# A change to a kernel

A Trainium2 kernel in Tile for eight cores. Each change is traced through the code before it is run; then its result is given, and at the end why.

## The inputs

From the reference program:

~~~python
D_MODEL = 1024
BATCH = 1
SEQ = 256
DEPTH = 2
CHUNK = 64
N_META = 16
Q_BLOCK = 128
EPS = 1e-6
ROPE_THETA = 10000.0
RET_HEADS = 4
RET_QK_DIM = 128
RET_V_DIM = 128
RET_QK_W = RET_HEADS * RET_QK_DIM
RET_WIDTH = RET_HEADS * RET_V_DIM
MLA_HEADS = 4
MLA_NOPE = 128
MLA_ROPE = 64
MLA_V = 128
MLA_Q_RANK = 256
MLA_KV_RANK = 128
MLA_WIDTH = MLA_HEADS * MLA_V
MIX_WIDTH = RET_WIDTH + MLA_WIDTH
IN_SIZES = (RET_QK_W, RET_QK_W, RET_WIDTH, RET_WIDTH, MLA_Q_RANK, MLA_KV_RANK, MLA_ROPE)
D_IN = sum(IN_SIZES)
IN_SPLITS = tuple(int(s) for s in np.cumsum(IN_SIZES)[:-1])
D_FF = 3584
N_EXPERTS = 8
TOP_K = 2
N_DENSE = (DEPTH + 1) // 2
N_MOE = DEPTH // 2
kernel_name = "hybrid_retention_mla_moe_chunk_causal"
_drawn_inputs = setup_float32
def setup_float32(seed: int = 0) -> dict:
    key = jax.random.key(0)
    ks = jax.random.split(key, 24)
    f32 = jnp.float32
    def nrm(k, shape, fan_in):
        return jax.random.normal(k, shape, f32) * (fan_in ** -0.5)
    def gain(k, shape):
        return 1.0 + 0.02 * jax.random.normal(k, shape, f32)
    return {
        "x": jax.random.normal(ks[0], (BATCH, SEQ, D_MODEL), f32),
        "meta_tokens": jax.random.normal(ks[1], (N_META, D_MODEL), f32),
        "attn_norm": gain(ks[2], (DEPTH, D_MODEL)),
        "w_in": nrm(ks[3], (DEPTH, D_MODEL, D_IN), D_MODEL),
        "q_norm": gain(ks[4], (DEPTH, MLA_Q_RANK)),
        "w_uq": nrm(ks[5], (DEPTH, MLA_Q_RANK, MLA_HEADS * (MLA_NOPE + MLA_ROPE)), MLA_Q_RANK),
        "kv_norm": gain(ks[6], (DEPTH, MLA_KV_RANK)),
        "w_ukv": nrm(ks[7], (DEPTH, MLA_KV_RANK, MLA_HEADS * (MLA_NOPE + MLA_V)), MLA_KV_RANK),
        "ret_out_gain": gain(ks[8], (DEPTH, RET_WIDTH)),
        "mla_out_gain": gain(ks[9], (DEPTH, MLA_WIDTH)),
        "w_out": nrm(ks[10], (DEPTH, MIX_WIDTH, D_MODEL), MIX_WIDTH),
        "ffn_norm": gain(ks[11], (DEPTH, D_MODEL)),
        "dense_w_gate": nrm(ks[12], (N_DENSE, D_MODEL, D_FF), D_MODEL),
        "dense_w_up": nrm(ks[13], (N_DENSE, D_MODEL, D_FF), D_MODEL),
        "dense_w_down": nrm(ks[14], (N_DENSE, D_FF, D_MODEL), D_FF),
        "router_w": nrm(ks[15], (N_MOE, D_MODEL, N_EXPERTS), D_MODEL),
        "moe_w_gate": nrm(ks[16], (N_MOE, N_EXPERTS, D_MODEL, D_FF), D_MODEL),
        "moe_w_up": nrm(ks[17], (N_MOE, N_EXPERTS, D_MODEL, D_FF), D_MODEL),
        "moe_w_down": nrm(ks[18], (N_MOE, N_EXPERTS, D_FF, D_MODEL), D_FF),
        "final_norm": gain(ks[19], (D_MODEL,)),
    }
def setup_float32(seed=0):
    import zlib
    import numpy as np
    out = dict(_drawn_inputs(seed))
    spreads = {}
    factors = {'ret_out_gain': 4.641, 'final_norm': 8.163, 'q_norm': 3.572, 'ffn_norm': 3.396}
    for name, (base, spread) in spreads.items():
        noise = np.random.default_rng([zlib.crc32(name.encode()), seed]).standard_normal(out[name].shape)
        drawn = base * np.exp(spread * noise) if base else spread * noise
        out[name] = __import__('jax').numpy.asarray(drawn.astype(out[name].dtype))
    for name, factor in factors.items():
        out[name] = (out[name] * factor).astype(out[name].dtype)
    return out
def setup_inputs():
    return {k: jnp.asarray(v).astype(jnp.bfloat16) for k, v in setup_float32(0).items()}
~~~

## The kernel

This version passes the check below. Parts that the changes do not touch are left out, as marked.

~~~python
import numpy as np
from concourse import mybir
import concourse.bass as bass
G8 = [list(range(8))]
AX = ("core_a", "core_b", "hbm")
BF, F16, F32 = mybir.dt.bfloat16, mybir.dt.float16, mybir.dt.float32
OP = mybir.AluOpType
AF = mybir.ActivationFunctionType
T = 272
NT = 256
EPS = 1e-6
CAP = 96
SLOTS = (80, 96)
TT3 = [(0, 80), (80, 96), (176, 96)]
def input_shard_spec():
    return {
        "w_out": (None, None, AX),
        "dense_w_gate": (None, None, AX),
        "dense_w_up": (None, None, AX),
        "dense_w_down": (None, AX, None),
        "moe_w_gate": (None, AX, None, None),
        "moe_w_up": (None, AX, None, None),
        "moe_w_down": (None, AX, None, None),
    }
def _chunk(p):
    return 0 if p < 16 else 1 + (p - 16) // 64
def _tables():
    pos = np.arange(T, dtype=np.float64)
# ... lines 29 to 61 left out
def math_log1p(x):
    return float(np.log1p(np.float64(x)))
def kernel(tc, ins, outs):
    nc = tc.nc
    V, S, P, PE, SY = nc.vector, nc.scalar, nc.gpsimd, nc.tensor, nc.sync
# ... lines 67 to 80 left out
    for s in range(8):
        t2_np[s, :, s] = 1
        t2_np[s, :, 8:8 + CAP] = np.arange(CAP)[None] - 4096.0
        t2_np[s, :, 104:232] = (pp[:, None] // 4 == pp[None] // 4) / 1024.0
        t2_np[s, :, 232:360] = tri.reshape(128, 256).view(np.float32)
# ... lines 86 to 93 left out
    id_d = nc.inline_tensor(np.eye(128, dtype=np.float16), name="id_tab")
    pid = nc.partition_id()
    h4 = pid % 4
    typ = pid // 4
    ndep = mybir.DependencyInfo(mybir.DependencyClass.Sync, mybir.DependencyReason.DATA)
    odep = mybir.DependencyInfo(mybir.DependencyClass.NoSync, mybir.DependencyReason.SCHED_ONLY)
    def after(d, *prev):
        for q in prev:
            tc.add_manual_dep(d.ins, q.ins.name, odep, reason="order")
        return d
    from contextlib import ExitStack
    with ExitStack() as es:
        wp = es.enter_context(tc.sbuf_pool(name="w", bufs=1))
        cp = es.enter_context(tc.sbuf_pool(name="c", bufs=1))
        bp = es.enter_context(tc.sbuf_pool(name="b", bufs=1))
        psp = es.enter_context(tc.psum_pool(name="ps", bufs=1))
        accp = es.enter_context(tc.psum_pool(name="acc", bufs=1))
        def ps(shape, dt=F32):
            return psp.tile(shape, dt, name="mm", tag="mm", bufs=6, padded_shape=None)
        def big(dt=F16, shape=(128, 8, T)):
            return bp.tile(list(shape), dt, name="big", tag="big", bufs=3)
        def t32(shape=(128, T)):
            return bp.tile(list(shape), F32, name="t32", tag="t32", bufs=6)
        def t16(shape=(128, T), dt=F16):
            return bp.tile(list(shape), dt, name="t16", tag="t16", bufs=8)
        CH = 24576
        base = 4 * CH
        w_in = [wp.tile([128, 4096], BF, name="win0", offset=base),
                wp.tile([128, 4096], BF, name="win1", offset=base + 32768)]
        wgu = wp.tile([128, 8, 896], BF, name="wgu", offset=base + 8192)
        wdn = wp.tile([128, 4, 1024], BF, name="wdn", offset=base + 24576)
        wo = [wp.tile([128, 8, 128], BF, name="wo0", offset=base + 22528),
              wp.tile([128, 8, 128], BF, name="wo1", offset=base + 40960)]
        wuq_r = [wp.tile([128, 2, 192], BF, name="wuq0", offset=base + 43008),
                 wp.tile([128, 2, 192], BF, name="wuq1", offset=base + 43776)]
        wukv_r = [wp.tile([128, 256], BF, name="wukv0", offset=base + 44544),
                  wp.tile([128, 256], BF, name="wukv1", offset=base + 45056)]
        xt = []
        x2 = ins["x"][0]
        for j, (a, n) in enumerate(TT3):
            t = wp.tile([128, 1024], BF, name=f"xt{j}", offset=3 * CH + 2048 * j)
# ... lines 135 to 138 left out
        ad.append(after(S.dma_start(out=xt[2][0:96, :], in_=x2[160:256, :]), ad[-1]))
        growA = cp.tile([16, 128], BF, name="growA")
        after(S.preload_act_table_set("natural_log_exp_and_others"), ad[-1])
        id16 = cp.tile([128, 128], F16, name="id16")
        pd = P.dma_start(out=id16[:], in_=id_d[:, :])
        pd = after(P.dma_start(out=growA[:], in_=ins["attn_norm"].rearrange("l (k p) -> (l k) p", p=128)), pd)
        def wret(l):
            return w_in[l][:].rearrange("p (k j c) -> p k j c", k=8, j=4)
        def wmla(l):
            return w_in[l][:, 0:3584].rearrange("p (k c) -> p k c", k=8)
        t1 = cp.tile([128, 672], F32, name="t1")
        qkpe = cp.tile([128, 2, T], F16, name="qkpe")
        qpe, kpe = qkpe[:, 0, :], qkpe[:, 1, :]
        dec = cp.tile([96, 3, T], F16, name="dec")
        def load_win():
            prev, nxt = list(order), []
            def nx(d):
                prev[:] = [after(d, *prev)]
            for arm in tc.Switch({mybir.EngineType.SP: SY.snap(typ)}, 2):
                prev = list(order)
                for l in range(2):
                    if arm == 0:
                        wr = ins["w_in"][l][:, 0:2048].rearrange("(k p) (j c) -> p k j c", p=128, c=512)
                        o = SY.snap(h4 * 128)
                        for j in (0, 1, 3, 2):
                            for hf in range(2):
                                ks = slice(4 * hf, 4 * hf + 4)
                                nx(SY.dma_start(out=wret(l)[:, ks, j, :], in_=wr[:, ks, j, bass.ds(o, 128)]))
                            if l == 0 and j == 1:
                                nx(SY.dma_start(out=t1[:], in_=t1_d[0, :, :]))
                            if l == 0 and j == 3:
                                nx(SY.dma_start(out=dec[:], in_=dec_d[bass.ds(SY.snap(h4), 1), :, :, :].rearrange("o p a t -> p (o a) t")))
                    else:
                        w = ins["w_in"][l].rearrange("(k p) c -> p k c", p=128)
                        for hf in range(4):
                            nx(SY.dma_start(out=wmla(l)[:, 2 * hf:2 * hf + 2, :], in_=w[:, 2 * hf:2 * hf + 2, 2048:2496]))
                        if l == 0:
                            nx(SY.dma_start(out=t1[:], in_=t1_d[1, :, :]))
# ... lines 177 to 184 left out
        grow = cp.tile([32, 128], BF, name="grow")
# ... lines 186 to 196 left out
        xo = wp.tile([128, 3, 128], BF, name="xo", offset=3 * CH + 6144)
        for j, (a, n) in enumerate(TT3):
            P.tensor_copy(xo[0:n, j, :], xt[j][0:n, bass.ds(ppid, 128)])
        idb = cp.tile([128, 128], BF, name="idb")
        V.tensor_copy(idb[:], id16[:])
        id32 = cp.tile([128, 128], F32, name="id32")
        V.tensor_copy(id32[:], id16[:])
        on8 = cp.tile([128, 128], BF, name="on8")
        V.memset(on8[:], 2.0 ** -8)
        on7 = cp.tile([128, 128], BF, name="on7")
        V.memset(on7[:], 2.0 ** -7)
        onc = cp.tile([128, 1], BF, name="onc")
        V.memset(onc[:], 1.0)
        oneps = cp.tile([8, 128], BF, name="oneps")
        V.memset(oneps[:], 2.0 ** -10)
        wz = on7[:].unsqueeze(1).to_broadcast([128, 4, 128])
        neg1 = cp.tile([1, 128], BF, name="neg1")
        V.memset(neg1[:], -1.0)
        pos1 = cp.tile([1, 128], BF, name="pos1")
        V.memset(pos1[:], 1.0)
        on16 = cp.tile([128, 1], F16, name="on16")
        V.memset(on16[:], 1.0)
        acc = [accp.tile([128, 512], F32, name=f"acc{i}") for i in range(2)]
        pend = []
        def mm(*a, **k):
            d = PE.matmul(*a, **k)
            if pend:
                after(d, pend[0])
                pend.clear()
            return d
        def warm(n, prev=None):
            for _ in range(n):
                d = PE.matmul(acc[1][:], on8[:], wz, start=True, stop=True, skip_group_check=True)
                if prev is not None:
                    after(d, prev)
                prev = d
            pend[:] = [prev]
            return prev
        def fill(n, prev):
            p = warm(n, prev)
            return p
        rs8 = [cp.tile([8, 2, T], BF, name=f"rs8{i}") for i in range(3)]
        V.memset(rs8[0][:], 0.0)
        epst = cp.tile([128, 2], F32, name="epst")
# ... lines 241 to 243 left out
        gcA = cp.tile([128, 16], F32, name="gcA")
# ... lines 245 to 249 left out
        sst = cp.tile([128, 4], F32, name="sst")
        sqj = wp.tile([128, 1024], F16, name="sqj", offset=3 * CH + 6912)
# ... lines 252 to 263 left out
        gc = cp.tile([128, 32], F32, name="gc")
        ghalf = cp.tile([128, 2], F32, name="ghalf")
        hown = cp.tile([128, T], F32, name="hown")
        hgo = cp.tile([128, T], F32, name="hgo")
        stream = []
        depth = [5]
        def sdma(o, i):
            d = after(SY.dma_start(out=o, in_=i), *order)
            order[:] = [d]
            if len(stream) >= depth[0]:
                tc.add_manual_dep(d.ins, stream[-depth[0]].ins.name, ndep, reason="pace")
            stream.append(d)
# ... lines 276 to 294 left out
        t2 = cp.tile([128, 936], F32, name="t2")
# ... lines 296 to 303 left out
        rw = cp.tile([128, 8], BF, name="rw")
        sdma(rw[:, 0:8], ins["router_w"][0][bass.ds(SY.snap(pid * 128), 128), :])
        fn8 = cp.tile([4, 256], BF, name="fn8")
# ... lines 307 to 310 left out
        WG, WU, WD = {}, {}, {}
        def load_chunk(c):
            o = (c % 6) * CH
            if c == 6:
                WG[6], WU[6], WD[6] = WG[0], WU[0], WD[0]
            else:
                new_chunk(c, o)
            for h in range(8):
                sdma(WG[c][:, h, :], mg[:, h, 512 * c:512 * c + 512])
            for h in range(8):
                sdma(WU[c][:, h, :], mu[:, h, 512 * c:512 * c + 512])
            for h in range(8):
                sdma(WD[c][:, h // 2, 512 * (h % 2):512 * (h % 2) + 512], md[:, 4 * c + h // 2, 512 * (h % 2):512 * (h % 2) + 512])
        def new_chunk(c, o):
            WG[c] = wp.tile([128, 8, 512], BF, name=f"wg{c}", offset=o)
            WU[c] = wp.tile([128, 8, 512], BF, name=f"wu{c}", offset=o + 8192)
            WD[c] = wp.tile([128, 4, 1024], BF, name=f"wd{c}", offset=o + 16384)
        for c in range(3):
            load_chunk(c)
        def rsq(dst, src, eb=0):
            S.activation(dst, src, AF.Ln, bias=epst[0:src.shape[0], eb:eb + 1])
            S.activation(dst, dst, AF.Exp, scale=-0.5)
        def bc(o, i, pat, kind="repeat"):
            with tc.collective(replica_groups=G8, shared_outs=[o], sems=1) as cc:
                (r,) = cc.sems
                inc = cc.remote_dma_broadcast_einops(o, i, remote_sem=r, **{kind: pat})
                cc.wait_inc(r, inc, acquire=[o])
        def rope_to(dst, p, sc, rows=128):
            a, b = t16(), t16()
            V.tensor_tensor(a[:], p[:], cs[:, 0, :], OP.mult)
            V.tensor_tensor(b[:], p[:], cs[:, 1, :], OP.mult)
            q = ps([128, T])
            PE.matmul(q[:], rp[:, 0, :], a[:], start=True, stop=False)
            PE.matmul(q[:], rp[:, 1, :], b[:], start=False, stop=True)
            V.tensor_tensor(dst, q[0:rows, :], sc[0:rows, :], OP.mult)
        def proj(w, hg):
            p = ps([128, T])
            for k in range(8):
                proj.last = mm(p[:], w[:, k, :], hg[:, k, :], start=(k == 0), stop=(k == 7))
            return p
        def rstd_bc(r8, prev=None):
            p = ps([128, T])
            for i in range(2):
                d = PE.matmul(p[:], oneps[:], r8[:, i, :], start=(i == 0), stop=(i == 1))
                if prev is not None:
                    after(d, prev)
            return p
        def head_out(yT, y, q0, l, typ_, extra=None):
            sq = t16(dt=BF)
            S.activation(sq[:, q0:], y[:, q0:], AF.Square)
# ... lines 361 to 371 left out
        wuq = [cp.tile([128, 2, 192], F16, name=f"wuqg{l}") for l in range(2)]
        wukv = [cp.tile([128, 256], F16, name=f"wukvg{l}") for l in range(2)]
        def fold(l, prev=None):
            for j in range(2):
                d = P.tensor_scalar(wuq[l][:, j, :], wuq_r[l][:, j, :], gc[:, 2 * l + j:2 * l + j + 1], None, OP.mult)
                if prev is not None:
                    after(d, prev)
            d = P.tensor_scalar(wukv[l][:], wukv_r[l][:], gc[:, 4 + l:5 + l], None, OP.mult)
            if prev is not None:
                after(d, prev)
        def late_setup():
            gps = ps([128, 32], BF)
            mm_t = PE.transpose(gps[:], grow[:], idb[0:32, 0:32])
            V.tensor_copy(gc[:], gps[:])
            V.tensor_scalar(ghalf[:], gc[:, 6:8], 0.5, None, OP.mult)
            ssp = ps([1, T])
            for j, (a, n) in enumerate(TT3):
                PE.transpose(ssp[:, a:a + n], sst[0:n, j:j + 1], id32[0:n, 0:n])
            V.tensor_copy(rs8[0][0:1, 0, :], ssp[:])
            V.tensor_tensor(rs8[0][0:1, 1, :], ssp[:], rs8[0][0:1, 0, :], OP.subtract)
        def late_hown():
            ops_ = ps([128, T], BF)
            for j, (a, n) in enumerate(TT3):
                PE.transpose(ops_[:, a:a + n], xo[0:n, j, :], idb[0:n, 0:n])
            S.copy(hown[:], ops_[:])
            S.activation(hgo[:], hown[:], AF.Copy, scale=gc[:, 10:11])
        def attention(l, hg, r8, yT, q0):
            with tc.If(pid < 4) as cmp:
                W = wret(l)
# ... lines 401 to 428 left out
                pt = bp.tile([96, 3, T], F16, name="pt", tag="pt", bufs=1)
# ... lines 430 to 444 left out
            with cmp.Else():
                W = wmla(l)
# ... lines 447 to 449 left out
                def cq(j):
                    p = proj(W[:, :, j * 128:(j + 1) * 128], hg)
                    V.tensor_copy(c16q[:, j, :], p[:])
                    S.activation(sqq[:, j, :], p[:], AF.Square)
                    return proj.last
# ... lines 455 to 503 left out
                sc = 192.0 ** -0.5
                qt = TT3 if q0 == 0 else [(16, 128), (144, 128)]
                mx_ = bp.tile([128, 3], BF, name="mxq", tag="mxq", bufs=1)
                mr = ps([1, T], BF)
                for i, (a_, n) in enumerate(qt):
                    ke = 80 if a_ == 0 else (176 if a_ == 16 else T)
                    sp = ps([128, T])
                    mm(sp[0:n, 0:ke], qn[:, a_:a_ + n], kn[:, 0:ke], start=True, stop=False)
                    PE.matmul(sp[0:n, 0:ke], qpe[0:69, a_:a_ + n], kpe[0:69, 0:ke], start=False, stop=True)
                    V.tensor_reduce(mx_[0:n, i:i + 1], sp[0:n, 0:ke], mybir.AxisListType.X, OP.max)
                los = [q0, 80, 144]
                sts = []
# ... lines 516 to 521 left out
                vp = ps([128, 3, 128])
                v = t16((128, 3, 128))
                warm(1, ml)
                for j, (ka, kn_) in enumerate(TT3):
                    mm(vp[0:kn_, j, :], cn[:, ka:ka + kn_], wukv[l][:, 128:256], start=True, stop=True)
                for i, (a_, n) in enumerate(qt):
                    ml = PE.transpose(mr[:, a_:a_ + n], mx_[0:n, i:i + 1], idb[0:n, 0:n])
                warm(1, ml)
                mrow = bp.tile([1, T], BF, name="row16", tag="row16", bufs=1)
                V.tensor_copy(mrow[:, q0:], mr[:, q0:])
                S.copy(v[0:80, 0, :], vp[0:80, 0, :])
                S.copy(v[0:96, 1:3, :], vp[0:96, 1:3, :])
                pt = bp.tile([96, 3, T], F16, name="pt", tag="pt", bufs=1)
                for j, (ka, kn_) in enumerate(TT3):
                    lo = los[j]
                    ml = mm(sts[j][0:kn_, lo:], neg1[:, 0:kn_], mrow[:, lo:], start=False, stop=True)
                    S.activation(pt[0:kn_, j, lo:], sts[j][0:kn_, lo:], AF.Exp, scale=sc)
                y = ps([128, T])
                sm = ps([1, T])
                for j, (ka, kn_) in enumerate(TT3):
                    lo = los[j]
                    sl = mm(sm[:, lo:], on16[0:kn_, :], pt[0:kn_, j, lo:], start=(j == 0), stop=(j == 2))
                pend[:] = [sl]
                for j, (ka, kn_) in enumerate(TT3):
                    lo = los[j]
                    ml = mm(y[:, lo:], v[0:kn_, j, :], pt[0:kn_, j, lo:], start=(j == 0), stop=(j == 2))
                sm2 = bp.tile([1, T], BF, name="row16", tag="row16", bufs=1)
                S.activation(sm2[:, q0:], sm[:, q0:], AF.Square, scale=EPS ** 0.5)
                sq = t16(dt=BF)
                S.activation(sq[:, q0:], y[:, q0:], AF.Square)
                p = ps([128, T])
                mm(p[:, q0:], pos1[:], sm2[:, q0:], start=True, stop=False)
                ml = PE.matmul(p[:, q0:], on7[:], sq[:, q0:], start=False, stop=True)
                ry = t32()
                S.activation(ry[:, q0:], p[:, q0:], AF.Ln)
                S.activation(ry[:, q0:], ry[:, q0:], AF.Exp, scale=-0.5)
                V.scalar_tensor_tensor(yT[:, q0:], y[:, q0:], gc[:, 8 + l:9 + l], ry[:, q0:], OP.mult, OP.mult)
                if l == 0:
                    fold(1)
                warm(10, ml)
                pend.clear()
        blk = {}
        def open_block(outs_, n):
            cm = tc.collective(replica_groups=G8, shared_outs=[o[:] for o in outs_], sems=n)
            blk.update(cm=cm, cc=cm.__enter__(), i=0)
        def close_block():
            blk["cm"].__exit__(None, None, None)
        def xchg(o, i, pat, kind="repeat"):
            cc = blk["cc"]
            sem = cc.sems[blk["i"]]
            blk["i"] += 1
            inc = cc.remote_dma_broadcast_einops(o, i, remote_sem=sem, **{kind: pat})
            cc.wait_inc(sem, inc, acquire=[o])
            return cc.last_trigger
        def layer_attn(l, hg, r8, q0):
            yT = bp.tile([128, T], F16, name="yT", tag="yT", bufs=1)
            attention(l, hg, r8, yT, q0)
            tq = T - q0
            yall = big(shape=(128, 8, tq))
            if l == 0:
                hg1 = wp.tile([128, 8, T], F16, name="hg1", offset=3 * CH)
                rec = wp.tile([128, 8, T], F16, name="reca", offset=3 * CH + 11136)
                hg2 = big()
                open_block([yall, hg1, rs8[1], rec, hg2, rs8[2]], 6)
                r = (hg1, rec, hg2)
            else:
                rec = big(F32, shape=(128, 8, 2, 73))
                open_block([yall, rec], 2)
                r = rec
            ysend = yT[:] if q0 == 0 else yT[:, q0:]
            xchg(yall[:], ysend, "R p f -> S p R f")
            p = ps([128, T])
            for k in range(8):
                wl = mm(p[:, 0:tq], wo[l][:, k, :], yall[:, k, :], start=(k == 0), stop=(k == 7))
            warm(2, wl)
            return p, r
        def send_h(p, gcol, r8, hg):
            pay = bp.tile([128, T], F16, name="pay16", tag="pay16", bufs=1)
            V.scalar_tensor_tensor(pay[:], p[:], gc[:, gcol:gcol + 1], hgo[:], OP.mult, OP.add)
            V.tensor_tensor(hown[:], p[:], hown[:], OP.add)
            xchg(hg[:], pay[:], "R p f -> S p R f")
            sqo = t16(dt=BF)
            S.activation(sqo[:], hown[:], AF.Square)
            sp = ps([1, T])
            warm(5, mm(sp[:], onc[:], sqo[:], start=True, stop=True))
            srow = bp.tile([1, 2, T], BF, name="srow", tag="srow", bufs=1)
            V.tensor_copy(srow[:, 0, :], sp[:])
            V.tensor_tensor(srow[:, 1, :], sp[:], srow[:, 0, :], OP.subtract)
            blk["t"] = xchg(r8[:], srow[:], "R p a f -> S (R p) a f")
            return hg
        warm(4, xlast)
        pend.clear()
        part = wp.tile([128, 8, T], F16, name="part", offset=3 * CH + 17792)
        p, (hg1, rec, hg2) = layer_attn(0, hg0, rs8[0], 0)
        hg = send_h(p, 10, rs8[1], hg1)
        S.activation(hgo[:], hown[:], AF.Copy, scale=gc[:, 13:14])
        act = wp.tile([128, 4, T], F16, name="act", offset=3 * CH + 8960)
        V.memset(act[64:128, 3, :], 0.0)
        def gu(col):
            p = ps([128, T])
            for k in range(8):
                mm(p[:], wgu[:, k, col:col + 128], hg[:, k, :], start=(k == 0), stop=(k == 7))
            return p
        rs = None
        for m in range(4):
            n = 128 if m < 3 else 64
            g = gu(128 * m if m < 3 else 768)
            if rs is None:
                rs = t32()
                rsq(rs[:], rstd_bc(rs8[1])[:])
            m1, t, m2 = t32(), t32(), t32()
            V.tensor_tensor(m1[0:n, :], g[0:n, :], rs[0:n, :], OP.mult)
            ltanh = S.activation(t[0:n, :], m1[0:n, :], AF.Tanh, scale=0.5)
            if m < 3:
                u = gu(384 + 128 * m)
                V.tensor_tensor(m2[:], u[:], rs[:], OP.mult)
            else:
                V.tensor_tensor(m2[0:n, :], g[64:128, :], rs[64:128, :], OP.mult)
            m3 = t32()
            (P if m < 3 else V).tensor_tensor(m3[0:n, :], m1[0:n, :], m2[0:n, :], OP.mult)
            V.scalar_tensor_tensor(act[0:n, m, :], t[0:n, :], 1.0, m3[0:n, :], OP.add, OP.mult)
        after(S.preload_act_table_set("natural_log_exp_and_others"), ltanh)
        dps = [None] * 8
        def down(m, ks):
            if dps[m] is None:
                dps[m] = ps([128, T])
            for k in ks:
                d = PE.matmul(dps[m][:], wdn[:, k, m * 128:(m + 1) * 128], act[:, k, :], start=(k == 0), stop=(k == 3), skip_group_check=True)
            if 3 in ks:
                if m % 2 == 0:
                    V.tensor_scalar(part[:, m, :], dps[m][:], 0.5, None, OP.mult)
                else:
                    S.mul(part[:, m, :], dps[m][:], 0.5)
            return d
        for m in range(4):
            down(m, (0, 1, 2))
        for m in range(4):
            down(m, (3,))
        for m in range(4, 8):
            d = down(m, (0, 1, 2, 3))
        warm(7, d)
        xchg(rec[:], part[:], "R p S f -> S p R f", "rearrange")
        p = ps([128, T])
        for k in range(8):
            wl = mm(p[:], id16[:], rec[:, k, :], start=(k == 0), stop=(k == 7))
        warm(2, wl)
        pin = wl
        hg = send_h(p, 13, rs8[2], hg2)
        close_block()
        depth[0] = 6
        load_chunk(3)
        depth[0] = 7
        load_chunk(4)
        p, rec = layer_attn(1, hg, rs8[2], 16)
        h16 = bp.tile([128, NT], F16, name="h16", tag="h16", bufs=1)
        V.tensor_tensor(h16[:], p[:, 0:NT], hown[:, 16:], OP.add)
        load_chunk(5)
        rwg = cp.tile([128, 8], F16, name="rwg")
        after(V.tensor_scalar(rwg[:], rw[:], gc[:, 11:12], None, OP.mult), pin)
        on1 = cp.tile([128, 1], BF, name="on1")
        V.memset(on1[:], 2.0 ** -10)
        sqo = t16((128, NT), BF)
        S.activation(sqo[:], h16[:], AF.Square)
        pay = bp.tile([128, 2, 73], F32, name="pay", tag="pay", bufs=1)
        hp = ps([128, 2, 128], F16)
        lp = ps([128, 2, 16])
        for tt in range(2):
            PE.transpose(hp[:, tt, :], h16[:, tt * 128:(tt + 1) * 128], id16[:])
            PE.matmul(lp[:, tt, 0:8], h16[:, tt * 128:(tt + 1) * 128], rwg[:], start=True, stop=True)
            rl = PE.matmul(lp[:, tt, 8:9], sqo[:, tt * 128:(tt + 1) * 128], on1[:], start=True, stop=True)
        warm(16, rl)
        S.copy(pay[:, :, 0:64].bitcast(F16), hp[:])
        V.tensor_copy(pay[:, :, 64:73], lp[:, :, 0:9])
        xchg(rec[:], pay[:], "R p a f -> S p R a f")
        close_block()
        ztan = cp.tile([1, 1], F32, name="ztan")
        lg = bp.tile([128, 2, 9], F32, name="lg", tag="lg", bufs=1)
        V.tensor_reduce(lg[:], rec[:, :, :, 64:73].rearrange("p r a e -> p a e r"), mybir.AxisListType.X, OP.add)
        r2 = bp.tile([128, 2], F32, name="r2", tag="r2", bufs=1)
        rsq(r2[:], lg[:, :, 8])
        S.activation(ztan[:], r2[0:1, 0:1], AF.Tanh)
        mx = bp.tile([128, 2, 8], F32, name="mx", tag="mx", bufs=1)
        lo_ = bp.tile([128, 2, 8], F32, name="lo_", tag="lo_", bufs=1)
        own = bp.tile([128, 2], F32, name="own", tag="own", bufs=1)
        V.tensor_tensor(lo_[:], lg[:, :, 0:8], oneh.unsqueeze(1).to_broadcast([128, 2, 8]), OP.mult)
        V.tensor_reduce(own[:], lo_[:], mybir.AxisListType.X, OP.add)
        for tt in range(2):
            V.max(mx[:, tt, :], lg[:, tt, 0:8])
        mk16 = bp.tile([128, 2], F16, name="mk16", tag="mk16", bufs=1)
# ... lines 711 to 715 left out
        pm = bp.tile([128, 2], F32, name="pm", tag="pm", bufs=1)
        V.scalar_tensor_tensor(pm[:], mk16[:], -4096.0, pp_[:], OP.mult, OP.add)
        cnt = ps([1, 1])
        for tt in range(2):
            wl = PE.matmul(cnt[:], mk16[:, tt:tt + 1], on16[:], start=(tt == 0), stop=(tt == 1))
        warm(3, wl)
        armi = cp.tile([1, 1], mybir.dt.int32, name="armi")
        al = V.tensor_scalar(armi[:], cnt[:], float(SLOTS[0]), float(CAP + 1), OP.max, OP.min)
        sel = bp.tile([128, 2, CAP], F16, name="sel", tag="sel", bufs=1)
        for tt in range(2):
            after(V.tensor_scalar(sel[:, tt, :], iot, pm[:, tt:tt + 1], r2[:, tt:tt + 1], OP.is_equal, OP.mult), al)
        gz = bp.tile([128, 2], F32, name="gz", tag="gz", bufs=1)
        gt = bp.tile([128, 2], F32, name="gt", tag="gt", bufs=1)
        fn16 = cp.tile([4, 256], F16, name="fn16")
        hrow = cp.tile([128, 256], F16, name="hrow")
        gfin = cp.tile([128, 256], F32, name="gfin")
        def gates(pin):
            after(V.tensor_scalar(gz[:], own[:], 2.0, None, OP.mult), pin)
            V.tensor_tensor(gz[:], gz[:], mx[:, :, 0], OP.subtract)
            V.tensor_tensor(gz[:], gz[:], mx[:, :, 1], OP.subtract)
            V.tensor_tensor(gz[:], gz[:], r2[:], OP.mult)
            S.activation(gt[:], gz[:], AF.Tanh, scale=0.5)
            V.tensor_scalar(gt[:], gt[:], 0.25, 0.25, OP.mult, OP.add)
            after(V.tensor_copy(fn16[:], fn8[:]), pin)
        def gates2(pin):
            gfp = ps([128, 256])
            after(PE.matmul(gfp[:], sel8, fn16[:], start=True, stop=True), pin)
            V.tensor_copy(gfin[:], gfp[:])
            hp = ps([128, 256])
            for hf in range(2):
                for tt in range(2):
                    for q in range(4):
                        PE.matmul(hp[:, 128 * hf:128 * hf + 128], eq[:, tt, q, :], rec[:, 2 * q + hf, tt, 0:64].bitcast(F16), start=(q == 0 and tt == 0), stop=(q == 3 and tt == 1))
            V.tensor_copy(hrow[:], hp[:])
        engs = [mybir.EngineType.PE, mybir.EngineType.Activation, mybir.EngineType.DVE, mybir.EngineType.SP]
        tc.switch_hint({e: pid // 8 for e in engs}, len(SLOTS) + 1, "moe")
        xg = bp.tile([128, 8, CAP], F16, name="xg", tag="xg", bufs=1)
        for q in range(4):
            xgp = ps([128, 2, CAP])
            for k in range(2):
                for tt in range(2):
                    xl = mm(xgp[:, k, :], rec[:, 2 * q + k, tt, 0:64].bitcast(F16), sel[:, tt, :], start=(tt == 0), stop=(tt == 1))
            if q == 2:
                for k in range(2):
                    S.activation(xg[:, 2 * q + k, :], xgp[:, k, :], AF.Copy, scale=gc[:, 16 + 2 * q + k:17 + 2 * q + k])
            else:
                V.tensor_tensor(xg[:, 2 * q:2 * q + 2, :], xgp[:], gc[:, 16 + 2 * q:18 + 2 * q].unsqueeze(2).to_broadcast([128, 2, CAP]), OP.mult)
        r3 = big(BF, (128, 8, 256))
        fall = big(BF, (128, 8, 256))
        wg1, wu1, wd1 = (w[1][:].rearrange("p k c -> p (k c)") for w in (WG, WU, WD))
        os_ = [wg1[:, 1024 * tt:1024 * tt + 1024] for tt in range(2)]
        def swiglu(gp, n, a2):
            th = bp.tile([128, CAP], F32, name="th", tag="th", bufs=3)
            lt = S.activation(th[:, 0:n], gp[:, 0, :], AF.Tanh, scale=0.5)
            a1 = bp.tile([128, CAP], F32, name="a1", tag="a1", bufs=3)
            V.scalar_tensor_tensor(a1[:, 0:n], th[:, 0:n], 1.0, gp[:, 0, :], OP.add, OP.mult)
            V.tensor_tensor(a2, a1[:, 0:n], gp[:, 1, :], OP.mult)
            return lt
        def gate_up(c, j, gp, x):
            for i, w in enumerate((WG[c], WU[c])):
                for k in range(8):
                    ul = PE.matmul(gp[:, i, :], w[:, k, j * 128:(j + 1) * 128], x(k), start=(k == 0), stop=(k == 7))
            return ul
        gp0 = ps([128, 2, CAP])
        gate_up(0, 0, gp0, lambda k: xg[:, k, :])
        a20 = cp.tile([128, CAP], BF, name="a20")
        swiglu(gp0, CAP, a20[:])
        def moe_fast(N):
            sgT = bp.tile([CAP, 2, 128], BF, name="sgT", tag="sgT", bufs=1)
            selg = bp.tile([128, 2, CAP], F16, name="selg", tag="selg", bufs=1)
            accv = [a[:, 0:4 * N].rearrange("p (m n) -> p m n", m=4) for a in acc]
            oT = wu1[:, 0:8 * CAP].rearrange("p (m n) -> p m n", m=8)
            oN = wu1[:, 1024:2048]
            a2s = {0: a20}
            od = [None, None]
            last = []
            def pin(d):
                if last:
                    after(d, last[0])
                    last.clear()
                return d
            def gu(f):
                c, j = divmod(f, 4)
                gp = ps([128, 2, N])
                for i, w in enumerate((WG[c], WU[c])):
                    for k in range(8):
                        ul = pin(PE.matmul(gp[:, i, :], w[:, k, j * 128:(j + 1) * 128], xg[:, k, 0:N], start=(k == 0), stop=(k == 7)))
                last[:] = [ul]
                a2s[f] = bp.tile([128, CAP], BF, name="a2", tag="a2", bufs=4)
                return ul, swiglu(gp, N, a2s[f][:, 0:N])
            def down(f):
                c, j = divmod(f, 4)
                for m in range(8):
                    d = pin(PE.matmul(accv[m // 4][:, m % 4, :], WD[c][:, j, m * 128:(m + 1) * 128], a2s[f][:, 0:N], start=(f == 0 and m % 4 == 0), stop=(f == 23), skip_group_check=True))
                last[:] = [d]
            def down_t(f):
                for h in range(2):
                    d = pin(PE.matmul(od[h][:], a2s[f][:, 0:N], WD[6][:, f - 24, 512 * h:512 * h + 512], start=False, stop=(f == 27), skip_group_check=True))
                last[:] = [d]
            for f in range(1, 28):
                if f == 6:
                    load_chunk(6)
                if f == 26:
                    od[:] = [ps([N, 512]) for _ in range(2)]
                ul, ltanh = gu(f)
                if f == 3:
                    gates(ul)
                    for tt in range(2):
                        V.tensor_scalar(selg[:, tt, 0:N], iot[:, 0:N], pm[:, tt:tt + 1], gt[:, tt:tt + 1], OP.is_equal, OP.mult)
                if f == 5:
                    gates2(ul)
                    sgp = ps([128, 2, 128], F16)
                    for tt in range(2):
                        after(PE.transpose(sgp[0:N, tt, :], selg[:, tt, 0:N], id16[:]), ul)
                    V.tensor_copy(sgT[0:N], sgp[0:N])
                if 2 <= f < 26:
                    down(f - 2)
                if f == 25:
                    for h in range(2):
                        (V.tensor_copy if h else S.copy)(oT[:, 4 * h:4 * h + 4, 0:N], accv[h])
                if f == 26:
                    for m in range(8):
                        d = pin(PE.matmul(od[m // 4][:, m % 4 * 128:m % 4 * 128 + 128], oT[:, m, 0:N], idb[:], start=(m % 4 == 0), stop=False, skip_group_check=True))
                    last[:] = [d]
                    down_t(24)
            after(S.preload_act_table_set("natural_log_exp_and_others"), ltanh)
            for f in range(25, 28):
                down_t(f)
            last.clear()
            V.tensor_copy(oN[0:N, 0:512], od[0][:])
            S.copy(oN[0:N, 512:1024], od[1][:])
            for hf in range(2):
                for tt in range(2):
                    op = ps([128, 512])
                    PE.matmul(op[:], sgT[0:N, tt, :], oN[0:N, hf * 512:hf * 512 + 512], start=True, stop=True)
                    (V.tensor_copy if (hf + tt) % 2 == 0 else S.copy)(os_[tt][:, hf * 512:(hf + 1) * 512], op[:])
        def moe_slow():
            N = NT
            sel2 = qkpe[:, :, 0:N]
            selg2 = hown[:, 0:256].bitcast(F16).rearrange("p (a n) -> p a n", a=2)
            sgT2 = hgo[:, 0:256].bitcast(BF).rearrange("p (s a t) -> p s a t", s=2, a=2)
            a2b = t1[:, 0:512].bitcast(BF).rearrange("p (j n) -> p j n", j=4)
            xs = [t32((128, 256)) for _ in range(4)]
            xv = [x[:].bitcast(F16).rearrange("p (k n) -> p k n", k=2) for x in xs]
            oacc = [bp.tile([128, 256], F32, name="t16", tag="t16", bufs=8) for _ in range(8)]
            oT2 = wd1[:, 0:2048].rearrange("p (m n) -> p m n", m=8)
            oN2 = wd1[:, 2048:4096].rearrange("p (s c) -> p s c", s=2)
            blocks = [(0, 96), (96, 96), (192, 64)]
            pm2 = bp.tile([128, 2, 3], F32, name="pm2", tag="pm2", bufs=1)
            for i, (b, n) in enumerate(blocks):
                V.tensor_scalar(pm2[:, :, i], pm[:], -float(b), None, OP.add)
            def select(dst, scale):
                for tt in range(2):
                    for i, (b, n) in enumerate(blocks):
                        V.tensor_scalar(dst[:, tt, b:b + n], iot[:, 0:n], pm2[:, tt, i:i + 1], scale[:, tt:tt + 1], OP.is_equal, OP.mult)
            select(sel2, r2)
            for k in range(8):
                xp = ps([128, N])
                for tt in range(2):
                    PE.matmul(xp[:], rec[:, k, tt, 0:64].bitcast(F16), sel2[:, tt, :], start=(tt == 0), stop=(tt == 1))
                V.tensor_scalar(xv[k // 2][:, k % 2, :], xp[:], gc[:, 16 + k:17 + k], None, OP.mult)
            for c in range(7):
                if c == 1:
                    load_chunk(6)
                for j in range(4):
                    gp = ps([128, 2, N])
                    ul = gate_up(c, j, gp, lambda k: xv[k // 2][:, k % 2, :])
                    for b, n in blocks:
                        ltanh = swiglu(gp[:, :, b:b + n], n, a2b[:, j, b:b + n])
                if c == 0:
                    gates(ul)
                    select(selg2, gt)
                if c == 1:
                    gates2(ul)
                    for st in range(2):
                        sgp = ps([128, 2, 128], F16)
                        for tt in range(2):
                            PE.transpose(sgp[:, tt, :], selg2[:, tt, st * 128:st * 128 + 128], id16[:])
                        V.tensor_copy(sgT2[:, st], sgp[:])
                for m in range(8):
                    dp = ps([128, N])
                    for j in range(4):
                        PE.matmul(dp[:], WD[c][:, j, m * 128:(m + 1) * 128], a2b[:, j, :], start=(j == 0), stop=(j == 3))
                    if c == 0:
                        V.tensor_copy(oacc[m][:], dp[:])
                    else:
                        V.tensor_tensor(oacc[m][:] if c < 6 else oT2[:, m, :], dp[:], oacc[m][:], OP.add)
            after(S.preload_act_table_set("natural_log_exp_and_others"), ltanh)
            for st in range(2):
                for h in range(4):
                    otp = ps([128, 2, 128], BF)
                    for m in range(2):
                        PE.transpose(otp[:, m, :], oT2[:, 2 * h + m, st * 128:st * 128 + 128], idb[:])
                    V.tensor_copy(oN2[:, st, 256 * h:256 * h + 256].rearrange("p (m c) -> p m c", m=2), otp[:])
            for hf in range(2):
                for tt in range(2):
                    op = ps([128, 512])
                    for st in range(2):
                        PE.matmul(op[:], sgT2[:, st, tt, :], oN2[:, st, hf * 512:hf * 512 + 512], start=(st == 0), stop=(st == 1))
                    V.tensor_copy(os_[tt][:, hf * 512:(hf + 1) * 512], op[:])
        open_block([r3, fall], 3)
        av = nc.values_load(armi[:], engines=engs, min_val=SLOTS[0], max_val=CAP + 1, skip_runtime_bounds_check_because="clamped to these bounds as it is written")
        so, ss_ = list(order), list(stream)
        for arm in tc.Switch({e: (av - (SLOTS[0] - 15)) // 16 for e in engs}, len(SLOTS) + 1, "moe"):
            order[:], stream[:] = so, ss_
            if arm < len(SLOTS):
                moe_fast(SLOTS[arm])
            else:
                moe_slow()
        hsum = ps([128, 256])
        mm(hsum[:], id16[:], hrow[:], start=True, stop=False, skip_group_check=True)
        for tt in range(2):
            xchg(r3[64 * tt:64 * tt + 64], os_[tt].rearrange("p (q c) -> p q c", q=4), "R (S a) q c -> S (a q) R c", "rearrange")
        for k in range(8):
            mm(hsum[:], idb[:], r3[:, k, :], start=False, stop=(k == 7), skip_group_check=True)
        jk = t32((128, 256))
        ss = bp.tile([128, 1], F32, name="ss", tag="ss", bufs=1)
        S.activation(jk[:], hsum[:], AF.Square, accum_out=ss[:])
        fs = ps([128, 1])
        PE.matmul(fs[:], gsum, ss[:], start=True, stop=True)
        rf = bp.tile([128, 1], F32, name="rf", tag="rf", bufs=1)
        rsq(rf[:], fs[:])
        fin = bp.tile([128, 256], BF, name="fin", tag="fin", bufs=1)
        V.scalar_tensor_tensor(fin[:], hsum[:], rf[:, 0:1], gfin[:], OP.mult, OP.mult)
        xchg(fall[:], fin[:], "R p c -> S p R c")
        close_block()
        for tt in range(2):
            (SY if tt == 0 else S).dma_start(out=out[0, tt * 128:(tt + 1) * 128, :].rearrange("(s a) (q c) -> (a q) s c", s=8, q=4), in_=fall[64 * tt:64 * tt + 64])
~~~

## The check

Each version is built for the chip and then run in the instruction-level simulator with its race detector on. The run must end, and the outputs must be finite and agree with the reference within bounds. A version can fail by a data race, a semaphore race, a deadlock, NaN or inf, wrong values, a read of memory that it has not written, or a refusal by the build. The simulator fills memory that was never written with NaN and refuses most reads of bytes that still belong to an earlier tile. Tile gives a tile its slot at its first write; tiles of one tag take their slots in the order in which the code first writes them, while other ready work may be reordered; a deadlock over slots is found when the kernel is built.

## Change 1, to the kernel above

~~~diff
--- before.py
+++ after.py
@@ -11,6 +11,7 @@
 EPS = 1e-6
 CAP = 96
 SLOTS = (80, 96)
+NE = 3
 TT3 = [(0, 80), (80, 96), (176, 96)]
 def input_shard_spec():
     return {
@@ -673,6 +674,7 @@
         depth[0] = 7
         load_chunk(4)
         p, rec = layer_attn(1, hg, rs8[2], 16)
+        engs = [mybir.EngineType.PE, mybir.EngineType.Activation, mybir.EngineType.DVE, mybir.EngineType.SP]
         h16 = bp.tile([128, NT], F16, name="h16", tag="h16", bufs=1)
         V.tensor_tensor(h16[:], p[:, 0:NT], hown[:, 16:], OP.add)
         load_chunk(5)
@@ -747,8 +749,6 @@
                     for q in range(4):
                         PE.matmul(hp[:, 128 * hf:128 * hf + 128], eq[:, tt, q, :], rec[:, 2 * q + hf, tt, 0:64].bitcast(F16), start=(q == 0 and tt == 0), stop=(q == 3 and tt == 1))
             V.tensor_copy(hrow[:], hp[:])
-        engs = [mybir.EngineType.PE, mybir.EngineType.Activation, mybir.EngineType.DVE, mybir.EngineType.SP]
-        tc.switch_hint({e: pid // 8 for e in engs}, len(SLOTS) + 1, "moe")
         xg = bp.tile([128, 8, CAP], F16, name="xg", tag="xg", bufs=1)
         for q in range(4):
             xgp = ps([128, 2, CAP])
@@ -766,27 +766,30 @@
         os_ = [wg1[:, 1024 * tt:1024 * tt + 1024] for tt in range(2)]
         def swiglu(gp, n, a2):
             th = bp.tile([128, CAP], F32, name="th", tag="th", bufs=3)
-            lt = S.activation(th[:, 0:n], gp[:, 0, :], AF.Tanh, scale=0.5)
+            lt = S.activation(th[:, 0:n], gp[0], AF.Tanh, scale=0.5)
             a1 = bp.tile([128, CAP], F32, name="a1", tag="a1", bufs=3)
-            V.scalar_tensor_tensor(a1[:, 0:n], th[:, 0:n], 1.0, gp[:, 0, :], OP.add, OP.mult)
-            V.tensor_tensor(a2, a1[:, 0:n], gp[:, 1, :], OP.mult)
+            V.scalar_tensor_tensor(a1[:, 0:n], th[:, 0:n], 1.0, gp[0], OP.add, OP.mult)
+            V.tensor_tensor(a2, a1[:, 0:n], gp[1], OP.mult)
             return lt
         def gate_up(c, j, gp, x):
             for i, w in enumerate((WG[c], WU[c])):
                 for k in range(8):
                     ul = PE.matmul(gp[:, i, :], w[:, k, j * 128:(j + 1) * 128], x(k), start=(k == 0), stop=(k == 7))
             return ul
-        gp0 = ps([128, 2, CAP])
-        gate_up(0, 0, gp0, lambda k: xg[:, k, :])
-        a20 = cp.tile([128, CAP], BF, name="a20")
-        swiglu(gp0, CAP, a20[:])
+        early = {}
+        for f in range(NE):
+            gp0 = ps([128, 2, CAP])
+            gate_up(0, f, gp0, lambda k: xg[:, k, :])
+            tag = ("yT", "pay16", "h16")[f]
+            early[f] = bp.tile([128, CAP], BF, name=tag, tag=tag, bufs=1)
+            swiglu((gp0[:, 0, :], gp0[:, 1, :]), CAP, early[f][:])
         def moe_fast(N):
             sgT = bp.tile([CAP, 2, 128], BF, name="sgT", tag="sgT", bufs=1)
             selg = bp.tile([128, 2, CAP], F16, name="selg", tag="selg", bufs=1)
             accv = [a[:, 0:4 * N].rearrange("p (m n) -> p m n", m=4) for a in acc]
             oT = wu1[:, 0:8 * CAP].rearrange("p (m n) -> p m n", m=8)
             oN = wu1[:, 1024:2048]
-            a2s = {0: a20}
+            a2s = dict(early)
             od = [None, None]
             last = []
             def pin(d):
@@ -796,10 +799,14 @@
                 return d
             def gu(f):
                 c, j = divmod(f, 4)
-                gp = ps([128, 2, N])
+                if f < 26:
+                    gp = ps([128, 2, N])
+                    gp = (gp[:, 0, :], gp[:, 1, :])
+                else:
+                    gp = tuple(ps([128, N])[:] for _ in range(2))
                 for i, w in enumerate((WG[c], WU[c])):
                     for k in range(8):
-                        ul = pin(PE.matmul(gp[:, i, :], w[:, k, j * 128:(j + 1) * 128], xg[:, k, 0:N], start=(k == 0), stop=(k == 7)))
+                        ul = pin(PE.matmul(gp[i], w[:, k, j * 128:(j + 1) * 128], xg[:, k, 0:N], start=(k == 0), stop=(k == 7)))
                 last[:] = [ul]
                 a2s[f] = bp.tile([128, CAP], BF, name="a2", tag="a2", bufs=4)
                 return ul, swiglu(gp, N, a2s[f][:, 0:N])
@@ -812,7 +819,7 @@
                 for h in range(2):
                     d = pin(PE.matmul(od[h][:], a2s[f][:, 0:N], WD[6][:, f - 24, 512 * h:512 * h + 512], start=False, stop=(f == 27), skip_group_check=True))
                 last[:] = [d]
-            for f in range(1, 28):
+            for f in range(NE, 28):
                 if f == 6:
                     load_chunk(6)
                 if f == 26:
@@ -828,8 +835,9 @@
                     for tt in range(2):
                         after(PE.transpose(sgp[0:N, tt, :], selg[:, tt, 0:N], id16[:]), ul)
                     V.tensor_copy(sgT[0:N], sgp[0:N])
-                if 2 <= f < 26:
-                    down(f - 2)
+                for e in range(0, f - 1) if f == NE else (f - 2,):
+                    if e < 24:
+                        down(e)
                 if f == 25:
                     for h in range(2):
                         (V.tensor_copy if h else S.copy)(oT[:, 4 * h:4 * h + 4, 0:N], accv[h])
@@ -842,13 +850,16 @@
             for f in range(25, 28):
                 down_t(f)
             last.clear()
-            V.tensor_copy(oN[0:N, 0:512], od[0][:])
-            S.copy(oN[0:N, 512:1024], od[1][:])
+            for h in range(2):
+                V.tensor_copy(oN[0:N, 512 * h:512 * h + 256], od[h][:, 0:256])
+                S.copy(oN[0:N, 512 * h + 256:512 * h + 512], od[h][:, 256:512])
             for hf in range(2):
                 for tt in range(2):
                     op = ps([128, 512])
-                    PE.matmul(op[:], sgT[0:N, tt, :], oN[0:N, hf * 512:hf * 512 + 512], start=True, stop=True)
+                    wl = PE.matmul(op[:], sgT[0:N, tt, :], oN[0:N, hf * 512:hf * 512 + 512], start=True, stop=True)
                     (V.tensor_copy if (hf + tt) % 2 == 0 else S.copy)(os_[tt][:, hf * 512:(hf + 1) * 512], op[:])
+            warm(13, wl)
+            pend.clear()
         def moe_slow():
             N = NT
             sel2 = qkpe[:, :, 0:N]
@@ -881,7 +892,7 @@
                     gp = ps([128, 2, N])
                     ul = gate_up(c, j, gp, lambda k: xv[k // 2][:, k % 2, :])
                     for b, n in blocks:
-                        ltanh = swiglu(gp[:, :, b:b + n], n, a2b[:, j, b:b + n])
+                        ltanh = swiglu((gp[:, 0, b:b + n], gp[:, 1, b:b + n]), n, a2b[:, j, b:b + n])
                 if c == 0:
                     gates(ul)
                     select(selg2, gt)
@@ -913,10 +924,10 @@
                     for st in range(2):
                         PE.matmul(op[:], sgT2[:, st, tt, :], oN2[:, st, hf * 512:hf * 512 + 512], start=(st == 0), stop=(st == 1))
                     V.tensor_copy(os_[tt][:, hf * 512:(hf + 1) * 512], op[:])
-        open_block([r3, fall], 3)
+        open_block([r3, fall], 4)
         av = nc.values_load(armi[:], engines=engs, min_val=SLOTS[0], max_val=CAP + 1, skip_runtime_bounds_check_because="clamped to these bounds as it is written")
         so, ss_ = list(order), list(stream)
-        for arm in tc.Switch({e: (av - (SLOTS[0] - 15)) // 16 for e in engs}, len(SLOTS) + 1, "moe"):
+        for arm in tc.Switch({e: (av - (SLOTS[0] - 15)) // 16 for e in engs}, len(SLOTS) + 1):
             order[:], stream[:] = so, ss_
             if arm < len(SLOTS):
                 moe_fast(SLOTS[arm])
@@ -931,13 +942,18 @@
         jk = t32((128, 256))
         ss = bp.tile([128, 1], F32, name="ss", tag="ss", bufs=1)
         S.activation(jk[:], hsum[:], AF.Square, accum_out=ss[:])
+        hgf = t32((128, 256))
+        V.tensor_tensor(hgf[:], hsum[:], gfin[:], OP.mult)
         fs = ps([128, 1])
         PE.matmul(fs[:], gsum, ss[:], start=True, stop=True)
         rf = bp.tile([128, 1], F32, name="rf", tag="rf", bufs=1)
         rsq(rf[:], fs[:])
         fin = bp.tile([128, 256], BF, name="fin", tag="fin", bufs=1)
-        V.scalar_tensor_tensor(fin[:], hsum[:], rf[:, 0:1], gfin[:], OP.mult, OP.mult)
-        xchg(fall[:], fin[:], "R p c -> S p R c")
+        V.tensor_scalar(fin[:, 0:128], hgf[:, 0:128], rf[:, 0:1], None, OP.mult)
+        S.activation(fin[:, 128:256], hgf[:, 128:256], AF.Copy, scale=rf[:, 0:1])
+        for tt in range(2):
+            pt_ = slice(64 * tt, 64 * tt + 64)
+            xchg(fall[pt_], fin[pt_], "R p c -> S p R c")
         close_block()
         for tt in range(2):
             (SY if tt == 0 else S).dma_start(out=out[0, tt * 128:(tt + 1) * 128, :].rearrange("(s a) (q c) -> (a q) s c", s=8, q=4), in_=fall[64 * tt:64 * tt + 64])
~~~

### Trace

1. The diff, in order.
   - `NE = 3` is new. `engs` moves up; `tc.switch_hint(..., "moe")` goes, and so does the `"moe"` argument of `tc.Switch`.
   - `swiglu` takes a pair of operands instead of a tile. `moe_slow` passes such a pair.
   - Three F-tiles are computed before the Switch into `early[0..2]`, in tags `yT`, `pay16`, `h16`, instead of one into `a20` (pool `cp`).
   - `gu` splits its PSUM into two tiles for f >= 26. The loop starts at 3, and the calls of `down` are rearranged.
   - `od` is evacuated in halves by V and S. `warm(13, wl)` then `pend.clear()` end the fast arm.
   - The last block gets 4 semaphores. `hgf` is a new `t32` tile. `fin` is written in halves and sent as two partition halves.

2. `engs` and the hint. The only remaining reads of `engs` are `values_load` and the Switch dictionary, both later in the same function than its new line. An unnamed Switch with two arguments already stands in `load_win` (`tc.Switch({...SP: SY.snap(typ)}, 2)`), so the call form is in use. The selector is unchanged: armi = 80 gives (80-65)//16 = 0, 81 to 96 give 1, 97 gives 2. That is three arms.

3. `early` slots: does a first write wait for ever, or land on live bytes? All three tags have bufs=1.
   - `yT` holds 128xT F16 = 544 B. Its last readers are layer 1's `xchg(yall[:], ysend, ...)`; that block is closed by `close_block()` before the early loop.
   - `pay16` (544 B) was last read by the `send_h` exchange for `hg2`, in the first block, closed earlier still.
   - `h16` (512 B) is read by the Square activation, the transposes and the `lp` matmuls, all written before `xchg(rec...)`.
   - Each new tile is 96 x 2 = 192 B, so no slot grows, and `cp` loses `a20`. None of the old tiles' readers depends on an early tile, so no cycle forms.

4. Early values. Trip f=0 calls `gate_up(0, 0, ...)`, f=2 calls `gate_up(0, 2, ...)`: columns 256:384 of `WG[0]`/`WU[0]`. In `gu`, `divmod(2, 4)` is (0, 2), the same columns. `gp0` stays a tile there, so `gp[:, i, :]` is valid, and `swiglu` gets the two slices. The two groups share a bank; the second `start` clears bits, not data, after the first group has ended, which the Trainium skill's PSUM page states for `first_mm`. All 96 columns of `xg` are written for the eight k, so `early[f][:, 0:N]` is defined for N = 80 and 96. Tag tuple length 3 equals NE.

5. The loop by hand. `a2s = dict(early)` holds 0, 1, 2.
   - f=3: `gu(3)`, gates, then `range(0, 2)`: down(0), down(1).
   - f=4: down(2). f=5: `gates2`, then down(3). f=15: down(13). f=25: down(23), then the `oT` copies.
   - f=26 and 27: e = 24, 25, both refused by `e < 24`.
   So 0 to 23 run once each in order, with `start` at f == 0 first in each bank of `acc` and `stop` at 23. Each `down(e)` finds `a2s[e]`, made earlier.
   Tag `a2` has 4 slots: at f=27 live are 25, 26, 27, with 24 read by `down_t(24)` at f=26. No stall without an end.

6. Does `load_chunk(6)` at f=6 overwrite chunk 0 too early? `WG[0]`/`WU[0]` are last read by `gu(3)` and `WD[0]` by down(3) at f=5. Both precede the load in code, so Tile sees write-after-read dependences. The `gates` and `gates2` trips 3 and 5 are still inside the range, so `selg`, `sgT`, `gfin` and `hrow` are written as before.

7. PSUM slots for f >= 26, tag `mm`, six banks. First-write order: gp26a, gp26b, od0, od1, gp27a, gp27b, then four `op`. With od0 and od1 live from f=26, four banks remain for two pairs: 2+2+2 = 6. The pairs are freed by `swiglu`, which needs nothing from later tiles. The `op` tiles take banks freed by gp26 and gp27, or by `od` after the `oN` copies. Those copies need `down_t(25..27)`, which need a2 tiles and the loaded `WD[6]`. No wait cycle. The tile object dropped after `ps([128, N])[:]` matters no more than `rstd_bc(rs8[1])[:]`: releases follow accessors.

8. Evacuation of `od`: V reads columns 0:256 and S 256:512 of one bank. Can V and S collide? The PSUM page calls two engines on one bank and quadrant a collision, reads included. The dependency tracker serializes same-bank pairs of two engines within a tensor; `cq` has the same pair (`V.tensor_copy` and `S.activation` of one `p`). Output ranges: h=0 gives 0:256 and 256:512, h=1 gives 512:768 and 768:1024, covering what the four `op` matmuls read. Tracking orders them.

9. `warm(13, wl)` writes `acc[1]`. Its last reader is the V copy of `accv[1]` at f=25, a tracked write-after-read on one tensor. `on8` and `on7` are constants in `cp`. `wl` is assigned inside `moe_fast`, in the same arm, so the ordering edge does not cross arms. `pend.clear()` empties the list, hence `mm(hsum...)` makes no edge into an arm.

10. `swiglu` in `moe_slow`: `gp[:, 0, b:b+n]` for (192, 64) has 64 columns, as `th[:, 0:64]` and `a2b[:, j, 192:256]` have. The slow arm writes no `early` tile and reads none. Its other operands are unaltered.

11. The final norm. `hgf` (1024 B in a 1088 B slot) is written by V from `hsum` in PSUM and `gfin` in SBUF: one PSUM input, legal. S reads `hsum` for Square; same tensor, serialized by the bank tracker. `jk` and `hgf` use two of six `t32` slots. `fin` is then (hsum*gfin)*rf in fp32 before the bf16 write, only a change of multiplication order. `AF.Copy` with a `[128,1]` scale is the form used for `hgo`; Copy is filler in every table set.

12. Semaphores. `open_block([r3, fall], 4)`; `xchg` takes sems[0], [1] for `r3` and [2], [3] for `fall`. Four calls, four semaphores, each met by one exchange and its own wait. Slices `fall[0:64]` and `fall[64:128]` are disjoint, with sources `fin[0:64]` and `fin[64:128]`, each needing both the V and the S half. The pattern `R p c -> S p R c` has p = 64 on both sides. Each closing DMA reads exactly the half that one exchange acquired. Acquiring a partition half of a shared output is already the form for `r3`.

13. Weighing. No step leaves a fault. The riskiest new accesses are the two-engine reads of one bank (`od[h]`, `hsum`), closed by same-bank serialization within a tensor, and the reuse of single-slot tags for `early`, closed by the finished readers in step 3. The half-partition exchange rests on `r3`'s precedent for acquisition. The forecast is a pass.

Verdict before the run: it passes the check (chance of passing: 88 in 100).

### Result

The version passed the check.

## Why change 1 passed

A near version deadlocked:

~~~text
concourse.bass_interp.DeadlockException: Deadlock detected!
Tile t16_3316 (needed by I-3537, InstTensorCopy from kernel.py::910) is waiting for a slot of tag 't16' (without tag= or offset=, a tile's tag is its name) of pool 'b' (bufs=8); all of that tag's slots are held by t16_1488, t16_1511, t16_1534, t16_3311, t16_3312, t16_3313, t16_3314, t16_3315.
Tile mm_3779 (needed by I-3780, InstMatmult from kernel.py::777) is waiting for a slot of tag 'mm' (without tag= or offset=, a tile's tag is its name) of pool 'ps' (bufs=6); all of that tag's slots are held by mm_3532, mm_3538, mm_3544, mm_3761, mm_3767, mm_3773.
[cut]
~~~

From that version to this one:

~~~diff
--- before.py
+++ after.py
@@ -781,5 +781,6 @@
             gp0 = ps([128, 2, CAP])
             gate_up(0, f, gp0, lambda k: xg[:, k, :])
-            early[f] = t16((128, CAP), BF)
+            tag = ("yT", "pay16", "h16")[f]
+            early[f] = bp.tile([128, CAP], BF, name=tag, tag=tag, bufs=1)
             swiglu((gp0[:, 0, :], gp0[:, 1, :]), CAP, early[f][:])
         def moe_fast(N):
~~~

The place most easily broken is where the three `early` tiles live. They are first written before the Switch, and `down(0)`, `down(1)` and `down(2)` in the fast arms read them. `moe_slow` never reads them, yet the near version's message shows they still hold slots there.

In the near version `early[f] = t16((128, CAP), BF)` took three of the eight `t16` slots. `moe_slow` makes `oacc`, eight tiles of `tag="t16"`, all live until chunk 6. 3 + 8 = 11 exceeds 8. The message lists three old holders, `t16_1488`, `t16_1511`, `t16_1534`, and five new ones, `t16_3311` to `t16_3315`; the sixth, `t16_3316`, waits. The three old ones are the `early` tiles: their numbers step by 23, which is what one pass of the early loop makes (one PSUM tile, sixteen matmuls, three SBUF tiles and the three instructions of `swiglu`), and moving only these tiles to other tags removed the deadlock. The `mm` line is likely a consequence: the stalled `InstTensorCopy` cannot free its `dp` bank.

The line that keeps it right is `tag = ("yT", "pay16", "h16")[f]`. No printed arm, and no printed line after the Switch, makes a tile of these tags, and their old tiles have been read by then. In the kernel before the change `a20` in `cp` protected the one early tile.

The deciding rule, that a tile holds its slot until all its accessors are done, other arms included, comes from the message, together with Tile's releases.

The trace in hindsight. Step 3 came nearest: it showed that the old readers of `yT`, `pay16` and `h16` are finished and that no slot grows. It looked only at what came before the new tiles, not at what they block afterwards. Step 10 rightly says the slow arm "writes no `early` tile and reads none", but did not ask whether the tiles still hold slots there; the near version's fault lay exactly in that. The pass settles, for the build and for the arms that the simulated run took, the doubts of step 7 on six `mm` banks, step 8 on `od` halves and step 12 on four semaphores. Step 8's collision question on the chip is not run.

To carry over. When tiles made before a Switch are read in only some arms, count them as holding their tag's slots in every arm, and add the slots each arm needs live at once from that tag.
